# A change to a kernel

A Trainium2 kernel in Tile. Each change is traced through the code before it is run; then its result is given, and at the end why.

## The inputs

From the reference program:

~~~python
D_MODEL = 1024
BATCH = 1
SEQ = 512
DEPTH = 2
CHUNK = 64
EPS = 1e-6
NEG_INF = -1e30
N_BRANCH = 3
BR_WIDTH = 512
SGU_BLOCK = 128
SGU_GROUPS = 8
SGU_GROUP_DIM = BR_WIDTH // SGU_GROUPS
MLA_HEADS = 8
MLA_NOPE = 64
MLA_ROPE = 32
MLA_V = 64
MLA_QK = MLA_NOPE + MLA_ROPE
MLA_Q_RANK = 256
MLA_KV_RANK = 128
ROPE_BASE = 10000.0
Q_BLOCK = 128
CA_HEADS = 8
CA_HEAD_DIM = BR_WIDTH // CA_HEADS
LEFT_CHUNKS = 8
BAND = (LEFT_CHUNKS + 1) * CHUNK
REL_CLIP = 128
IN_WIDTHS = (BR_WIDTH, BR_WIDTH, BR_WIDTH,
             MLA_Q_RANK, MLA_KV_RANK, MLA_ROPE, BR_WIDTH,
             BR_WIDTH, BR_WIDTH, BR_WIDTH, BR_WIDTH,
             N_BRANCH * D_MODEL)
D_IN = sum(IN_WIDTHS)
kernel_name = "hybrid_sgu_mla_chunkattn_streaming"
_drawn_inputs = setup_inputs
def setup_inputs(seed: int = 0) -> dict:
    key = jax.random.key(seed)
    ks = jax.random.split(key, 16)
    f32 = jnp.float32
    L, D = DEPTH, D_MODEL
    nrm = lambda k, shape, s: jax.random.normal(k, shape, f32) * s
    return {
        "x": jax.random.normal(ks[0], (BATCH, SEQ, D), f32),
        "w_in": nrm(ks[1], (L, D, D_IN), D ** -0.5),
        "pre_g": 1.0 + nrm(ks[2], (L, D), 0.1),
        "post_g": 1.0 + nrm(ks[3], (L, D), 0.1),
        "sgu_ln_g": 1.0 + nrm(ks[4], (L, BR_WIDTH), 0.1),
        "sgu_ln_b": nrm(ks[5], (L, BR_WIDTH), 0.02),
        "sgu_w": nrm(ks[6], (L, SGU_GROUPS, SGU_BLOCK, SGU_BLOCK), SGU_BLOCK ** -0.5),
        "sgu_b": 1.0 + nrm(ks[7], (L, SGU_GROUPS, SGU_BLOCK), 0.1),
        "mla_q_norm_g": 1.0 + nrm(ks[8], (L, MLA_Q_RANK), 0.1),
        "mla_kv_norm_g": 1.0 + nrm(ks[9], (L, MLA_KV_RANK), 0.1),
        "mla_w_uq": nrm(ks[10], (L, MLA_Q_RANK, MLA_HEADS * MLA_QK), MLA_Q_RANK ** -0.5),
        "mla_w_ukv": nrm(ks[11], (L, MLA_KV_RANK, MLA_HEADS * (MLA_NOPE + MLA_V)), MLA_KV_RANK ** -0.5),
        "ca_rel_bias": nrm(ks[12], (L, CA_HEADS, 2 * REL_CLIP + 1), 0.5),
        "w_branch": nrm(ks[13], (L, N_BRANCH, BR_WIDTH, D), BR_WIDTH ** -0.5),
        "gate_b": nrm(ks[14], (L, N_BRANCH, D), 0.1),
        "w_out": nrm(ks[15], (L, D, D), D ** -0.5),
    }
def setup_inputs(seed=0):
    import zlib
    import numpy as np
    out = dict(_drawn_inputs(seed))
    spreads = {}
    factors = {'sgu_ln_b': 4.672, 'mla_q_norm_g': 4.733, 'mla_kv_norm_g': 2.946}
    for name, (base, spread) in spreads.items():
        noise = np.random.default_rng([zlib.crc32(name.encode()), seed]).standard_normal(out[name].shape)
        drawn = base * np.exp(spread * noise) if base else spread * noise
        out[name] = __import__('jax').numpy.asarray(drawn.astype(out[name].dtype))
    for name, factor in factors.items():
        out[name] = (out[name] * factor).astype(out[name].dtype)
    return out
~~~

## The kernel

This version passes the check below. Parts that the changes do not touch are left out, as marked.

~~~python
from contextlib import ExitStack
import concourse.bass as bass
import concourse.tile as tile
from concourse import bass_utils, mybir
from concourse.masks import make_identity
from concourse._compat import with_exitstack
F32 = mybir.dt.float32
F32R = mybir.dt.float32r
AF = mybir.ActivationFunctionType
ALU = mybir.AluOpType
AX = mybir.AxisListType
PSUM = bass.MemoryType.PSUM
P = 128
L = 2
D = 1024
S = 512
KT = D // P
TB = S // P
BW = 512
BT = BW // P
H = 8
QK = 96
NOPE = 64
ROPE = 32
HALF = ROPE // 2
# ... lines 26 to 58 stand in the diff
    x1 = dr.tile([S, D], F32, name="x1")
    ZB = 3 * PTS + 2 * P
    g_.memset(PT_h[:, ZB:ZB + P].bitcast(F32), 0.0)
    g_.memset(PT_l[:, ZB:ZB + P].bitcast(F32), 0.0)
    cnt = [0]
    def split_w(src_ap, cols, pool=True):
        raw = wp.tile([P, 1024], F32, name="wraw", tag="wraw", bufs=3)
        nc.sync.dma_start(out=raw[:, :cols], in_=src_ap)
        hi = wp.tile([P, 1024], F32R, name="whi", tag="whi", bufs=4)
        lo = wp.tile([P, 1024], F32R, name="wlo", tag="wlo", bufs=4)
        s_.copy(out=hi[:, :cols], in_=raw[:, :cols])
        e = v_
        if pool:
            cnt[0] += 1
            e = g_ if cnt[0] % 2 == 0 else v_
        e.tensor_tensor(out=lo[:, :cols], in0=raw[:, :cols], in1=f32(hi[:, :cols]), op=ALU.subtract)
        return hi, lo
    def mm3(ps, lh, ll, rh, rl, start, stop):
        t_.matmul(out=ps, lhsT=lh, rhs=rh, start=start, stop=False)
        t_.matmul(out=ps, lhsT=lh, rhs=rl, start=False, stop=False)
        t_.matmul(out=ps, lhsT=ll, rhs=rh, start=False, stop=stop)
    def main():
# ... lines 81 to 129 stand in the diff
        ps = main()
        tbs = slice(tb * P, (tb + 1) * P)
        for j, (hi, lo) in enumerate(pieces):
            for kk in range(2):
                kt = 2 * j + kk
                mm3(ps[:, :n], A_h[:, kt, tbs], A_l[:, kt, tbs],
                    hi[:, kk * n:(kk + 1) * n], lo[:, kk * n:(kk + 1) * n], kt == 0, kt == KT - 1)
        return ps
    def fm_unit(src, done):
        hi, lo = split_w(src, 1024)
        ps = main()
        for kt in range(KT):
            mm3(ps, hi[:, kt * P:(kt + 1) * P], lo[:, kt * P:(kt + 1) * P],
                A_h[:, kt, :], A_l[:, kt, :], kt == 0, kt == KT - 1)
            if kt == KT // 2 - 1:
                yield 2.56
        done(ps)
        yield 2.56
# ... lines 148 to 164 stand in the diff
                th = tmp_t()
                s_.activation(out=th, in_=ps, func=AF.Tanh, scale=0.5,
                              bias=c["gbh"][:, i * KT + m:i * KT + m + 1])
# ... lines 168 to 179 stand in the diff
            else:
                v_.scalar_tensor_tensor(out=th, in0=th, scalar=1.0, in1=pb, op0=ALU.add, op1=ALU.mult)
# ... lines 182 to 190 stand in the diff
        for tb in range(TB):
            ps = tm_unit(pv, BW, tb)
            st = sm.tile([P, 6], F32, name="bst", tag="bst")
            v_.bn_stats(out=st, in_=ps)
            mv = sm.tile([P, 2], F32, name="bmv", tag="bmv")
            v_.bn_aggr(out=mv, in_=st)
            ve = sm.tile([P, 1], F32, name="bve", tag="bve")
            g_.tensor_scalar(out=ve, in0=mv[:, 1:2], scalar1=EPS, scalar2=None, op0=ALU.add)
            r = sm.tile([P, 1], F32, name="br", tag="br")
            g_.tensor_tensor(out=r, in0=ve, in1=mhalf[:, 0:1], op=ALU.pow)
            vn = tmp_t()
# ... lines 202 to 247 stand in the diff
    def ca_qk(l, kind, p, qk):
        hi, lo = qtile("qh"), qtile("ql")
        qk[(kind, p)] = (hi, lo)
        def done(ps):
            if kind == 0:
                s_.activation(out=hi, in_=ps, func=AF.Copy, scale=0.125)
                v_.scalar_tensor_tensor(out=lo, in0=ps, scalar=0.125, in1=f32(hi), op0=ALU.mult, op1=ALU.subtract)
            else:
                split_ps(hi, lo, ps)
# ... lines 257 to 263 stand in the diff
        nn = max(n, 256)
        ps = pss.tile([P, S], F32, name="ps_s", tag="ps_s")
        qs = slice(qb * P, (qb + 1) * P)
        mm3(ps[:, :nn], qh[:, qs], ql[:, qs], kh[:, :nn], kl[:, :nn], True, True)
        return ps, n
    def norm_p(pp, n, se):
        rc = sm.tile([P, 1], F32, name="rc", tag="rc")
        v_.reciprocal(out=rc, in_=se)
        v_.tensor_scalar(out=pp[:, :n], in0=pp[:, :n], scalar1=rc, scalar2=None, op0=ALU.mult)
    def turn_p(pp, qb):
        n = (qb + 1) * P
        pt = tpsum()
        for kb in range(qb + 1):
            t_.transpose(pt[:, kb * P:(kb + 1) * P], pp[:, kb * P:(kb + 1) * P], ident)
        src = pt[:, :n].rearrange("p (k q) -> p k q", k=qb + 1)
        def dst(T):
            b = T[:, qb * P:(qb + 1) * P]
            return bass.AP(b.tensor, b.offset, [list(b.ap[0]), [PTS, qb + 1], [1, P]])
        s_.copy(out=dst(PT_h), in_=src)
        v_.tensor_tensor(out=dst(PT_l), in0=src, in1=f32(dst(PT_h)), op=ALU.subtract)
    def av(h):
        po = pso.tile([P, S], F32, name="po", tag="po")
        for kb in range(TB):
            q0 = min(kb, 2) * P
            n = S - q0
            o = kb * PTS + q0
            lv = vt[:, kb, h * P:(h + 1) * P]
            t_.matmul(out=po[:, q0:], lhsT=lv, rhs=PT_h[:, o:o + n], start=kb == 0, stop=False)
            t_.matmul(out=po[:, q0:], lhsT=lv, rhs=PT_l[:, o:o + n], start=False, stop=kb == TB - 1)
        return po
    def add_halves(po, yo, j):
# ... lines 295 to 302 stand in the diff
        return y
    def split_v(tb, hs, ps_v, nh):
        dv = vt[:, tb, hs * P:(hs + nh) * P].rearrange("p (h s c) -> p h s c", s=2, c=64)
        s_.copy(out=dv[:, :, 0, :], in_=ps_v)
        v_.tensor_tensor(out=dv[:, :, 1, :], in0=ps_v, in1=f32(dv[:, :, 0, :]), op=ALU.subtract)
    def ca_v(l):
        pc = [split_w(wtm[l, 3, j], 1024, False) for j in range(4)]
        for tb in range(TB):
            ps = tm_unit(pc, BW, tb)
# ... lines 312 to 318 stand in the diff
    def ca_p(h, qb, q, k, bias):
        b0 = (h % 2) * 64
        bs = slice(b0, b0 + 64)
        ps, n = scores(q[0][bs], q[1][bs], k[0][bs], k[1][bs], qb)
        pp = p_t(qb)
        mx = sm.tile([P, 1], F32, name="mx", tag="mx")
        v_.tensor_tensor_reduce(out=pp[:, :n], in0=ps[:, :n], in1=bias[:, S - n:S], scale=1.0, scalar=-3e38,
                                op0=ALU.add, op1=ALU.max, accum_out=mx)
        nm = sm.tile([P, 1], F32, name="nm", tag="nm")
        g_.tensor_scalar(out=nm, in0=mx, scalar1=-1.0, scalar2=None, op0=ALU.mult)
        se = sm.tile([P, 1], F32, name="se", tag="se")
        s_.activation(out=pp[:, :n], in_=pp[:, :n], func=AF.Exp, bias=nm, accum_out=se)
        norm_p(pp, n, se)
        return pp
    def mla_p(qb, q, k):
        sc = QK ** -0.5
        ps, n = scores(q[0][0:QK], q[1][0:QK], k[0][0:QK], k[1][0:QK], qb)
        v_.memset(ps[0:64, n - 64:n], NEG)
        nm = sm.tile([P, 1], F32, name="nm", tag="nm")
        v_.tensor_reduce(out=nm, in_=ps[:, :n], axis=AX.X, op=ALU.max, negate=True)
        ns = sm.tile([P, 1], F32, name="mx", tag="mx")
        g_.tensor_scalar(out=ns, in0=nm, scalar1=sc, scalar2=None, op0=ALU.mult)
        pp = p_t(qb)
        se = sm.tile([P, 1], F32, name="se", tag="se")
        s_.activation(out=pp[:, :n], in_=ps[:, :n], func=AF.Exp, bias=ns, scale=sc, accum_out=se)
        norm_p(pp, n, se)
        return pp
    def rope(e, x1_, x2_, cs, sn, view):
        ts = [tmp_t(), tmp_t()]
        tv = [view(ts[i // 2][:, (i % 2) * 256:(i % 2) * 256 + 256]) for i in range(4)]
        e.tensor_tensor(out=tv[0], in0=x1_, in1=cs, op=ALU.mult)
        e.tensor_tensor(out=tv[1], in0=x2_, in1=sn, op=ALU.mult)
        e.tensor_tensor(out=tv[2], in0=x1_, in1=sn, op=ALU.mult)
# ... lines 352 to 358 stand in the diff
        for tb in range(TB):
            ps = tm_unit(pc, 416, tb)
            ss = sm.tile([P, 4], F32, name="ss", tag="ss")
            j = tmp_t()
# ... lines 363 to 370 stand in the diff
            yield 4.2
        rope(g_, krp[:, :, 0:HALF], krp[:, :, HALF:ROPE], cos, sin,
             lambda t: t[:, 0:64].rearrange("p (a b) -> p a b", b=HALF))
    def mla_c(c, st):
        ct = []
        for k in range(3):
# ... lines 377 to 383 stand in the diff
            ct.append(y)
            yield 0.3
        st["ct"] = ct
    def mla_up(l, hh, st):
        ct, krp = st["ct"], st["krp"]
        qh, ql = split_w(wuq[l, hh], 768, False)
        kh, kl = split_w(wukv[l, hh], 512, False)
        st["v", hh] = (kh, kl)
        st["k"] = []
        for tb in range(TB):
            tbs = slice(tb * P, (tb + 1) * P)
            ps = main()
            for kt in range(2):
                mm3(ps[:, 0:384], ct[kt][0][:, tbs], ct[kt][1][:, tbs],
                    qh[:, kt * 384:(kt + 1) * 384], ql[:, kt * 384:(kt + 1) * 384], kt == 0, kt == 1)
# ... lines 399 to 405 stand in the diff
            st["k"].append(kt_)
            yield 1.3
        qv = YT[:, :, 0:384].rearrange("p t (h c) -> p t h c", c=QK)
        sh = [P, TB, 4, HALF]
        rope(v_, qv[:, :, :, NOPE:NOPE + HALF], qv[:, :, :, NOPE + HALF:QK],
             cos.unsqueeze(2).broadcast_to(sh), sin.unsqueeze(2).broadcast_to(sh),
# ... lines 412 to 424 stand in the diff
        for tb in range(TB):
            t_.transpose(pt[0:QK, tb * P:(tb + 1) * P], src[tb][:, hl * QK:(hl + 1) * QK], ident)
        hi, lo = qtile("qh"), qtile("ql")
        split_ps(hi[0:QK], lo[0:QK], pt[0:QK])
        return hi, lo
    def run(gen):
        r = None
        for r in gen:
            pass
# ... lines 434 to 609 stand in the diff
    x = np.asarray(i['x'])
    w = np.asarray(i['w_in'])
    def tm(a, n):
        K = a.shape[1]
        return a.reshape(L, K // 256, 2, P, n).transpose(0, 1, 3, 2, 4).reshape(L, K // 256, P, 2 * n)
    def fm(a):
        K, M = a.shape[1:]
        return a.reshape(L, K // P, P, M // P, P).transpose(0, 3, 2, 1, 4).reshape(L, M // P, P, K)
    r = {'x': x.reshape(S, D)}
    r['wtm'] = np.stack([tm(w[:, :, a:a + 512], 512) for a in (512, 0, 1024, 3488)], 1)
    r['wqd'] = tm(w[:, :, 1536:1952], 416)
    r['wfm'] = fm(np.concatenate([w[:, :, a:a + 512] for a in (2464, 2976, 4000, 1952)], 2))
    r['wgate'] = fm(w[:, :, 4512:])
    uq = np.asarray(i['mla_w_uq'])
    r['wuq'] = np.stack([tm(uq[:, :, h * 384:(h + 1) * 384], 384)[:, 0] for h in range(2)], 1)
# ... lines 625 to 649 stand in the diff
    import concourse.bacc as _bacc
    import concourse.tile as _tile
    from concourse import mybir as _mybir
    from concourse.bass_utils import run_bass_kernel_spmd as _run
    lay = _layout(inputs)
    nc = _bacc.Bacc("TRN2", target_bir_lowering=False, num_devices=1)
    arrays, args = {}, []
    for name in _INS:
        a = _np.ascontiguousarray(lay[name])
        arrays[f"in_{name}_dram"] = a
        args.append(nc.dram_tensor(f"in_{name}_dram", a.shape, _mybir.dt.from_np(a.dtype), kind="ExternalInput").ap())
    for i, (shape, dtype) in enumerate(_OUTS):
        dt = _mybir.dt.from_np(_np.dtype(dtype))
        args.append(nc.dram_tensor(f"out_{i}_dram", shape, dt, kind="ExternalOutput").ap())
# ... lines 664 to 667 left out
~~~

## The check

Each version is built for the chip and then run in the instruction-level simulator with its race detector on. The run must end, and the outputs must be finite and agree with the reference within bounds. A version can fail by a data race, a semaphore race, a deadlock, NaN or inf, wrong values, a read of memory that it has not written, or a refusal by the build. The simulator fills memory that was never written with NaN and refuses most reads of bytes that still belong to an earlier tile. Tile gives a tile its slot at its first write; tiles of one tag take their slots in the order in which the code first writes them, while other ready work may be reordered; a deadlock over slots is found when the kernel is built. The race detector takes semaphore waits and drains, with what follows from them, as order. Queue order serves between TensorE's matmuls and transposes, except in the row-tile case below; on another engine it does not order a compute instruction's write after an earlier compute instruction's read, whatever the distance. It also counts as data races, when nothing orders them, two engines on one PSUM bank and 32-partition quadrant, reads included; two matmuls from different row tiles of one tiling mode into one bank and quadrant; and two Pool instructions in which different Q7 cores both read or both write the same 16 partitions, the cores being counted from each operand's start partition. A wait on an engine's compute instruction covers its earlier compute instructions. Most reads of SBUF or PSUM bytes last written under another tensor's name are refused, padding included.

## Change 1, to the kernel above

~~~diff
--- before.py
+++ after.py
@@ -26,33 +26,35 @@
 EPS = 1e-6
 NEG = -1e30
 PTS = 384
+LAG = 3
+RATE = 4.0
 def f32(ap):
     return ap.bitcast(F32)
 @with_exitstack
 def trunk_kernel(ctx, tc, x, wtm, wqd, wuq, wukv, wfm, wgate, wbr, wout,
-                 pre_g, post_g, ln_g, ln_b, sgu_wt, sgu_bt, mla_g, rel, gate_b,
-                 cosd, sind, out):
+                 cols, post_g, ln_g, ln_b, sgu_wt, rel, csnd, out):
     nc = tc.nc
     v_, s_, g_, t_ = nc.vector, nc.scalar, nc.gpsimd, nc.tensor
     cst = ctx.enter_context(tc.tile_pool(name="cst", bufs=1))
     wp = ctx.enter_context(tc.tile_pool(name="wp", bufs=4))
     wk = ctx.enter_context(tc.tile_pool(name="wk", bufs=1))
     sm = ctx.enter_context(tc.tile_pool(name="sm", bufs=4))
-    psm = ctx.enter_context(tc.tile_pool(name="psm", bufs=4, space=PSUM))
+    psm = ctx.enter_context(tc.tile_pool(name="psm", bufs=3, space=PSUM))
     pss = ctx.enter_context(tc.tile_pool(name="pss", bufs=2, space=PSUM))
-    pst = ctx.enter_context(tc.tile_pool(name="pst", bufs=1, space=PSUM))
+    pst = ctx.enter_context(tc.tile_pool(name="pst", bufs=2, space=PSUM))
     pso = ctx.enter_context(tc.tile_pool(name="pso", bufs=1, space=PSUM))
     dr = ctx.enter_context(tc.tile_pool(name="dr", bufs=1, space=bass.MemoryType.DRAM))
     ident = cst.tile([P, P], F32, name="ident")
     make_identity(nc, ident)
     mhalf = cst.tile([P, 4], F32, name="mhalf")
     g_.memset(mhalf, -0.5)
-    cos = cst.tile([P, TB, HALF], F32, name="cos")
-    sin = cst.tile([P, TB, HALF], F32, name="sin")
+    csn = cst.tile([P, 2 * TB, HALF], F32, name="csn")
+    cos, sin = csn[:, 0:TB, :], csn[:, TB:2 * TB, :]
     A_h = cst.tile([P, KT, S], F32R, name="A_h")
     A_l = cst.tile([P, KT, S], F32R, name="A_l")
     mrg = cst.tile([P, KT, S], F32, name="mrg")
     YT = cst.tile([P, TB, BW], F32, name="YT")
+    X = cst.tile([P, 2 * BT, S], F32R, name="X")
     vt = cst.tile([P, TB, 2 * BW], F32R, name="vt")
     PT_h = cst.tile([P, TB * PTS + P], F32R, name="PT_h")
     PT_l = cst.tile([P, TB * PTS + P], F32R, name="PT_l")
@@ -81,49 +83,53 @@
         return psm.tile([P, S], F32, name="pm", tag="pm")
     def tpsum():
         return pst.tile([P, S], F32, name="pt", tag="pt")
-    def rstd_of(ssum, n, k):
+    def rstd_of(ssum, n):
         ms = sm.tile([P, 4], F32, name="ms", tag="ms")
-        g_.tensor_scalar(out=ms[:, :k], in0=ssum, scalar1=1.0 / n, scalar2=EPS, op0=ALU.mult, op1=ALU.add)
+        g_.tensor_scalar(out=ms[:, 0:1], in0=ssum, scalar1=1.0 / n, scalar2=EPS, op0=ALU.mult, op1=ALU.add)
         r = sm.tile([P, 4], F32, name="rs", tag="rs")
-        g_.tensor_tensor(out=r[:, :k], in0=ms[:, :k], in1=mhalf[:, :k], op=ALU.pow)
+        g_.tensor_tensor(out=r[:, 0:1], in0=ms[:, 0:1], in1=mhalf[:, 0:1], op=ALU.pow)
         return r
+    def rstd_rows(ss):
+        ms = sm.tile([P, 4], F32, name="ms", tag="ms")
+        v_.scalar_tensor_tensor(out=ms[:, 0:1], in0=ss[:, 0:1], scalar=EPS, in1=ss[:, 1:2], op0=ALU.add, op1=ALU.add)
+        r = sm.tile([P, 4], F32, name="rs", tag="rs")
+        g_.tensor_tensor(out=r[:, 0:1], in0=ms[:, 0:1], in1=mhalf[:, 0:1], op=ALU.pow)
+        return r
+    def x_rows(tb):
+        return mrg[:, 2 * tb:2 * tb + 2, :]
     def qtile(nm):
         return wk.tile([P, S], F32R, name=nm, tag="qk", bufs=8)
-    def bias_t():
-        return wk.tile([P, S], F32, name="bias", tag="bias", bufs=2)
-    def kn_t():
-        return wk.tile([P, 4 * QK], F32, name="kn", tag="kn", bufs=4)
+    def bk_t(n):
+        return wk.tile([P, n], F32, name="bk", tag="bk", bufs=4)
     def tmp_t():
-        return wk.tile([P, S], F32, name="tmp", tag="tmp", bufs=3)
+        return wk.tile([P, S], F32, name="tmp", tag="tmp", bufs=4)
     def p_t(qb):
         return wk.tile([P, (qb + 1) * P], F32, name=f"pp{qb}", tag=f"pp{qb}", bufs=1)
-    def norm_x(l, tb, xa, xb, consts):
+    def norm_x(tb, c):
+        xr = x_rows(tb)
         ss = sm.tile([P, 4], F32, name="ss", tag="ss")
         j = tmp_t()
-        s_.activation(out=j, in_=xa, func=AF.Square, accum_out=ss[:, 0:1])
-        s_.activation(out=j, in_=xb, func=AF.Square, accum_out=ss[:, 1:2])
-        sq = sm.tile([P, 4], F32, name="sq", tag="sq")
-        g_.tensor_tensor(out=sq[:, 0:1], in0=ss[:, 0:1], in1=ss[:, 1:2], op=ALU.add)
-        r = rstd_of(sq[:, 0:1], D, 1)
-        for hf, xx in enumerate((xa, xb)):
+        for hf in range(2):
+            s_.activation(out=j, in_=xr[:, hf, :], func=AF.Square, scale=D ** -0.5, accum_out=ss[:, hf:hf + 1])
+        r = rstd_rows(ss)
+        for hf in range(2):
             xs = tmp_t()
-            v_.tensor_scalar(out=xs, in0=xx, scalar1=r[:, 0:1], scalar2=None, op0=ALU.mult)
+            v_.tensor_scalar(out=xs, in0=xr[:, hf, :], scalar1=r[:, 0:1], scalar2=None, op0=ALU.mult)
             pt = tpsum()
             for k in range(4):
                 t_.transpose(pt[:, k * P:(k + 1) * P], xs[:, k * P:(k + 1) * P], ident)
             for k in range(4):
                 d = hf * 4 + k
                 sl = (slice(None), d, slice(tb * P, (tb + 1) * P))
-                pg = consts["pre"][:, d:d + 1]
+                pg = c["pre"][:, d:d + 1]
                 s_.activation(out=A_h[sl], in_=pt[:, k * P:(k + 1) * P], func=AF.Copy, scale=pg)
                 v_.scalar_tensor_tensor(out=A_l[sl], in0=pt[:, k * P:(k + 1) * P], scalar=pg,
                                         in1=f32(A_h[sl]), op0=ALU.mult, op1=ALU.subtract)
     def load_consts(l):
-        c = {}
-        for nm, src, n in (("pre", pre_g, KT), ("gb", gate_b, 3 * KT), ("sb", sgu_bt, H), ("mg", mla_g, 3)):
-            c[nm] = cst.tile([P, n], F32, name=f"c_{nm}_{l}")
-            nc.sync.dma_start(out=c[nm], in_=src[l])
-        c["gbh"] = cst.tile([P, 3 * KT], F32, name=f"c_gbh_{l}")
+        t = cst.tile([P, 4 * KT + H + 3], F32, name=f"col_{l}")
+        nc.sync.dma_start(out=t, in_=cols[l])
+        c = {"pre": t[:, 0:KT], "gb": t[:, KT:4 * KT], "sb": t[:, 4 * KT:4 * KT + H], "mg": t[:, 4 * KT + H:]}
+        c["gbh"] = cst.tile([P, 3 * KT], F32, name=f"gbh_{l}")
         g_.tensor_scalar(out=c["gbh"], in0=c["gb"], scalar1=0.5, scalar2=None, op0=ALU.mult)
         return c
     def tm_unit(pieces, n, tb):
@@ -148,17 +154,18 @@
     def split_ps(hi, lo, ps):
         s_.copy(out=hi, in_=ps)
         v_.tensor_tensor(out=lo, in0=ps, in1=f32(hi), op=ALU.subtract)
-    def silu2(ps):
+    def silu2(ps, long):
         th = tmp_t()
         s_.activation(out=th, in_=ps, func=AF.Tanh, scale=0.5)
-        zs = wk.tile([P, S], F32, name="zs", tag="zs", bufs=2)
+        zs = wk.tile([P, S], F32, name="zs", tag="zs", bufs=2) if long else th
         v_.scalar_tensor_tensor(out=zs, in0=th, scalar=1.0, in1=ps, op0=ALU.add, op1=ALU.mult)
         return zs
-    def y_pair(tag):
-        return (wk.tile([P, S], F32R, name=tag + "h", tag=tag + "h", bufs=4),
-                wk.tile([P, S], F32R, name=tag + "l", tag=tag + "l", bufs=4))
+    def yb_pair():
+        return (wk.tile([P, S], F32R, name="ybh", tag="ybh", bufs=4),
+                wk.tile([P, S], F32R, name="ybl", tag="ybl", bufs=4))
+    def x_pair(k):
+        return X[:, k, :], X[:, BT + k, :]
     def gate_units(l, c, i, ys, last):
-        brw = None
         for m in range(KT):
             ths = []
             def tanh(ps):
@@ -168,12 +175,10 @@
                 ths.append(th)
             yield from fm_unit(wgate[l, i * KT + m], tanh)
             th = ths[0]
-            if m % 2 == 0:
-                brw = split_w(wbr[l, i, m // 2], 1024)
+            bh, bl = split_w(wbr[l, i, m], BW)
             pb = main()
-            o = (m % 2) * BW
             for kt in range(BT):
-                mm3(pb, brw[0][:, o + kt * P:o + (kt + 1) * P], brw[1][:, o + kt * P:o + (kt + 1) * P],
+                mm3(pb, bh[:, kt * P:(kt + 1) * P], bl[:, kt * P:(kt + 1) * P],
                     ys[kt][0], ys[kt][1], kt == 0, kt == BT - 1)
             if i == 0:
                 v_.scalar_tensor_tensor(out=mrg[:, m, :], in0=th, scalar=1.0, in1=pb, op0=ALU.add, op1=ALU.mult)
@@ -182,9 +187,9 @@
                 e = v_ if last else g_
                 e.tensor_tensor(out=mrg[:, m, :], in0=mrg[:, m, :], in1=th, op=ALU.add)
             yield 2.56
-    def sgu_v(l, c):
-        lng = bias_t()
-        lnb = bias_t()
+    def sgu_v(l):
+        lng = wk.tile([P, S], F32, name="lng", tag="zs", bufs=2)
+        lnb = wk.tile([P, S], F32, name="lnb", tag="zs", bufs=2)
         nc.sync.dma_start(out=lng, in_=ln_g[l:l + 1, :].broadcast_to([P, BW]))
         nc.sync.dma_start(out=lnb, in_=ln_b[l:l + 1, :].broadcast_to([P, BW]))
         pv = [split_w(wtm[l, 0, j], 1024, False) for j in range(4)]
@@ -202,46 +207,46 @@
             v_.tensor_scalar(out=vn, in0=ps, scalar1=mv[:, 0:1], scalar2=r, op0=ALU.subtract, op1=ALU.mult)
             g_.tensor_tensor(out=vn, in0=vn, in1=lng, op=ALU.mult)
             g_.tensor_tensor(out=vn, in0=vn, in1=lnb, op=ALU.add)
-            s_.copy(out=vt[:, tb, 0:BW], in_=vn)
-            v_.tensor_tensor(out=vt[:, tb, BW:], in0=vn, in1=f32(vt[:, tb, 0:BW]), op=ALU.subtract)
-            yield 5.1
-    def sgu_u(l):
-        pu = [split_w(wtm[l, 1, j], 1024, False) for j in range(4)]
-        for tb in range(TB):
-            ps = tm_unit(pu, BW, tb)
-            s_.copy(out=YT[:, tb, :], in_=ps)
+            hi, lo = x_pair(tb)
+            s_.copy(out=hi, in_=vn)
+            v_.tensor_tensor(out=lo, in0=vn, in1=f32(hi), op=ALU.subtract)
             yield 5.1
     def sgu_mix(l, c):
         raw = wp.tile([P, 1024], F32, name="wraw", tag="wraw", bufs=3)
         nc.sync.dma_start(out=raw, in_=sgu_wt[l])
         g_.affine_select(out=raw.rearrange("p (g t) -> p g t", g=H), in_=raw.rearrange("p (g t) -> p g t", g=H),
                          pattern=[[0, H], [1, P]], compare_op=ALU.is_ge, fill=0.0, base=0, channel_multiplier=-1)
-        wh = wp.tile([P, 1024], F32R, name="whi", tag="whi", bufs=4)
-        wl = wp.tile([P, 1024], F32R, name="wlo", tag="wlo", bufs=4)
+        wh, wl = PT_h[:, 0:1024], PT_l[:, 0:1024]
         s_.copy(out=wh, in_=raw)
         v_.tensor_tensor(out=wl, in0=raw, in1=f32(wh), op=ALU.subtract)
         for g in range(H):
             gs = slice(g * P, (g + 1) * P)
-            ps = main()
+            cs = slice(g * 64, (g + 1) * 64)
+            ps = pss.tile([P, S], F32, name="ps_s", tag="ps_s")
             po = ps[:, 0:TB * 64].rearrange("p (b c) -> p b c", b=TB)
-            mm3(po, wh[:, gs], wl[:, gs], vt[:, :, g * 64:(g + 1) * 64], vt[:, :, BW + g * 64:BW + (g + 1) * 64],
-                True, True)
-            uu = YT[:, :, g * 64:(g + 1) * 64]
-            v_.scalar_tensor_tensor(out=uu, in0=po, scalar=c["sb"][:, g:g + 1], in1=uu, op0=ALU.add, op1=ALU.mult)
-        yield 2.6
+            mm3(po, wh[:, gs], wl[:, gs], X[:, 0:BT, cs], X[:, BT:2 * BT, cs], True, True)
+            s_.activation(out=mrg[:, 0:TB, cs], in_=po, func=AF.Identity, bias=c["sb"][:, g:g + 1])
+            if g % 4 == 3:
+                yield 1.3
+    def sgu_u(l):
+        pu = [split_w(wtm[l, 1, j], 1024, False) for j in range(4)]
+        for tb in range(TB):
+            ps = tm_unit(pu, BW, tb)
+            v_.tensor_tensor(out=mrg[:, tb, :], in0=ps, in1=mrg[:, tb, :], op=ALU.mult)
+            yield 5.1
     def sgu_z(l):
         pz = [split_w(wtm[l, 2, j], 1024, False) for j in range(4)]
         for tb in range(TB):
             ps = tm_unit(pz, BW, tb)
-            zs = silu2(ps)
-            g_.tensor_tensor(out=YT[:, tb, :], in0=YT[:, tb, :], in1=zs, op=ALU.mult)
+            zs = silu2(ps, False)
+            g_.tensor_tensor(out=mrg[:, tb, :], in0=mrg[:, tb, :], in1=zs, op=ALU.mult)
             yield 5.1
     def sgu_y(ys):
         for k in range(BT):
             pt = tpsum()
             for tb in range(TB):
-                t_.transpose(pt[:, tb * P:(tb + 1) * P], YT[:, tb, k * P:(k + 1) * P], ident)
-            y = y_pair("ya")
+                t_.transpose(pt[:, tb * P:(tb + 1) * P], mrg[:, tb, k * P:(k + 1) * P], ident)
+            y = x_pair(k)
             split_ps(y[0], y[1], pt)
             ys.append(y)
             yield 0.3
@@ -257,7 +262,7 @@
         yield from fm_unit(wfm[l, kind * 4 + p], done)
     def z_unit(l, kind, p, zd):
         def done(ps):
-            zd[p] = silu2(ps)
+            zd[p] = silu2(ps, True)
         yield from fm_unit(wfm[l, kind * 4 + p], done)
     def scores(qh, ql, kh, kl, qb):
         n = (qb + 1) * P
@@ -295,8 +300,7 @@
         tt = tmp_t()
         s_.copy(out=tt[0:64], in_=po[64:128])
         v_.tensor_tensor(out=yo[64 * j:64 * j + 64], in0=po[0:64], in1=tt[0:64], op=ALU.add)
-    def finish_y(yo, zs, tag):
-        y = y_pair(tag)
+    def finish_y(yo, zs, y):
         g_.tensor_tensor(out=yo, in0=yo, in1=zs, op=ALU.mult)
         s_.copy(out=y[0], in_=yo)
         v_.tensor_tensor(out=y[1], in0=yo, in1=f32(y[0]), op=ALU.subtract)
@@ -312,7 +316,7 @@
             split_v(tb, 0, ps.rearrange("p (h c) -> p h c", c=64), H)
             yield 5.1
     def ca_bias(l, h):
-        bias = bias_t()
+        bias = bk_t(S)
         nc.sync.dma_start(out=bias, in_=rel[l, h])
         g_.memset(bias[0:64, S - 64:S], NEG)
         return bias
@@ -352,7 +356,7 @@
         e.tensor_tensor(out=tv[3], in0=x2_, in1=cs, op=ALU.mult)
         e.tensor_tensor(out=x1_, in0=tv[0], in1=tv[1], op=ALU.subtract)
         e.tensor_tensor(out=x2_, in0=tv[2], in1=tv[3], op=ALU.add)
-    def mla_down(l, c, st):
+    def mla_down(l, st):
         pc = [split_w(wqd[l, j], 832, False) for j in range(4)]
         krp = wk.tile([P, TB, ROPE], F32, name="krp", tag="krp")
         st["krp"] = krp
@@ -363,8 +367,8 @@
             s_.activation(out=j[:, 0:256], in_=ps[:, 0:256], func=AF.Square, accum_out=ss[:, 0:1])
             s_.activation(out=j[:, 256:384], in_=ps[:, 256:384], func=AF.Square, accum_out=ss[:, 1:2])
             s_.copy(out=krp[:, tb, :], in_=ps[:, 384:416])
-            rq = rstd_of(ss[:, 0:1], 256, 1)
-            rk = rstd_of(ss[:, 1:2], 128, 1)
+            rq = rstd_of(ss[:, 0:1], 256)
+            rk = rstd_of(ss[:, 1:2], 128)
             v_.tensor_scalar(out=YT[:, tb, 0:256], in0=ps[:, 0:256], scalar1=rq[:, 0:1], scalar2=None, op0=ALU.mult)
             v_.tensor_scalar(out=YT[:, tb, 256:384], in0=ps[:, 256:384], scalar1=rk[:, 0:1], scalar2=None,
                              op0=ALU.mult)
@@ -377,7 +381,7 @@
             pt = tpsum()
             for tb in range(TB):
                 t_.transpose(pt[:, tb * P:(tb + 1) * P], YT[:, tb, k * P:(k + 1) * P], ident)
-            y = y_pair("ya")
+            y = yb_pair()
             mg = c["mg"][:, k:k + 1]
             s_.activation(out=y[0], in_=pt, func=AF.Copy, scale=mg)
             v_.scalar_tensor_tensor(out=y[1], in0=pt, scalar=mg, in1=f32(y[0]), op0=ALU.mult, op1=ALU.subtract)
@@ -399,7 +403,7 @@
             s_.copy(out=YT[:, tb, 0:384], in_=ps[:, 0:384])
             ps = main()
             mm3(ps[:, 0:256], ct[2][0][:, tbs], ct[2][1][:, tbs], kh[:, 0:256], kl[:, 0:256], True, True)
-            kt_ = kn_t()
+            kt_ = bk_t(4 * QK)
             kv = kt_.rearrange("p (h c) -> p h c", c=QK)
             s_.copy(out=kv[:, :, 0:NOPE], in_=ps[:, 0:256].rearrange("p (h c) -> p h c", c=NOPE))
             g_.tensor_copy(out=kv[:, :, NOPE:QK], in_=krp[:, tb:tb + 1, :].broadcast_to([P, 4, ROPE]))
@@ -412,13 +416,15 @@
              lambda t: t.rearrange("p (a h b) -> p a h b", h=4, b=HALF))
     def mla_v(l, hh, st):
         ct = st["ct"]
-        kh, kl = st["v", hh]
+        kh, kl = st.pop(("v", hh))
         for tb in range(TB):
             tbs = slice(tb * P, (tb + 1) * P)
             ps = main()
             mm3(ps[:, 0:256], ct[2][0][:, tbs], ct[2][1][:, tbs], kh[:, 256:512], kl[:, 256:512], True, True)
             split_v(tb, hh * 4, ps[:, 0:256].rearrange("p (h c) -> p h c", c=64), 4)
             yield 0.4
+        if hh == 1:
+            del st["ct"]
     def mla_qk(st, hl, which):
         src = st["k"] if which else [YT[:, tb, :] for tb in range(TB)]
         pt = tpsum()
@@ -434,176 +440,133 @@
         return r
     def step(gen):
         return next(gen, None)
-    xs = []
     for tb in range(TB):
-        xa, xb = qtile("xa"), qtile("xb")
-        nc.sync.dma_start(out=f32(xa), in_=x[tb * P:(tb + 1) * P, 0:512])
-        nc.sync.dma_start(out=f32(xb), in_=x[tb * P:(tb + 1) * P, 512:1024])
-        xs.append((f32(xa), f32(xb)))
+        nc.sync.dma_start(out=x_rows(tb), in_=x[tb * P:(tb + 1) * P, :].rearrange("p (a b) -> p a b", a=2))
         if tb == 0:
             cl = [load_consts(0)]
     for tb in range(TB):
-        norm_x(0, tb, *xs[tb], cl[0])
-    nc.sync.dma_start(out=cos, in_=cosd)
-    nc.sync.dma_start(out=sin, in_=sind)
-    cl.append(load_consts(1))
+        norm_x(tb, cl[0])
+    dgen = None
     for l in range(L):
         c = cl[l]
-        if l == 0:
-            vgen = sgu_v(l, c)
-        run(vgen)
         qk, zc, zb, st = {}, {}, {}, {}
         ya, yc, yb = [], [], []
-        run(ca_qk(l, 0, 0, qk))
-        run(ca_qk(l, 1, 0, qk))
-        run(sgu_u(l))
-        run(ca_qk(l, 0, 1, qk))
+        if l == 0:
+            dgen = mla_down(l, st)
+            step(dgen)
+            nc.sync.dma_start(out=csn, in_=csnd)
+            cl.append(load_consts(1))
+        else:
+            st = st1
+        run(dgen)
+        vgen = sgu_v(l)
+        step(vgen)
+        run(mla_c(c, st))
+        run(vgen)
+        run(mla_up(l, 0, st))
+        run(mla_v(l, 0, st))
+        run(z_unit(l, 3, 0, zb))
         run(sgu_mix(l, c))
-        run(ca_qk(l, 1, 1, qk))
-        run(ca_v(l))
+        bq = {(0, w): mla_qk(st, 0, w) for w in range(2)}
         ga = gate_units(l, c, 0, ya, False)
-        gc = gate_units(l, c, 2, yc, False)
+        gb = gate_units(l, c, 1, yb, False)
         def part(g, n):
             for _ in range(3 * n):
                 yield next(g)
-        def fill_c():
-            yield from sgu_z(l)
-            yield from z_unit(l, 2, 0, zc)
-            yield from sgu_y(ya)
-            yield from part(ga, 2)
-            yield from ca_qk(l, 0, 2, qk)
-            yield from ca_qk(l, 1, 2, qk)
-            yield from part(ga, 1)
-            yield from z_unit(l, 2, 1, zc)
-            yield from part(ga, 1)
-            yield from ca_qk(l, 0, 3, qk)
-            yield from ca_qk(l, 1, 3, qk)
-            yield from part(ga, 2)
-            yield from z_unit(l, 2, 2, zc)
-            yield from part(ga, 2)
-            yield from mla_down(l, c, st)
-            yield from z_unit(l, 2, 3, zc)
-            yield from mla_c(c, st)
-            yield from mla_up(l, 0, st)
-        def fill_b():
-            yield from z_unit(l, 3, 0, zb)
-            yield from mla_v(l, 0, st)
-            yield from z_unit(l, 3, 1, zb)
-            yield from part(gc, 3)
-            yield from z_unit(l, 3, 2, zb)
-            yield from part(gc, 1)
-            yield from mla_v(l, 1, st)
-            yield from part(gc, 1)
-            yield from z_unit(l, 3, 3, zb)
-            yield from gc
-        fc, fb = fill_c(), fill_b()
-        credit = [0.0]
-        def fill(g, us):
-            credit[0] += us
-            while credit[0] > 0:
-                t = next(g, None)
-                if t is None:
-                    break
-                credit[0] -= t
-        pps, bias, bq, yos = {}, {0: ca_bias(l, 0)}, {}, {}
-        up1 = None
-        for i in range(16 * TB + 3):
+        units = [(0, sgu_u(l)), (0, z_unit(l, 3, 1, zb)), (0, sgu_z(l)), (10, mla_up(l, 1, st)), (10, mla_v(l, 1, st)),
+                 (0, sgu_y(ya)), (11, z_unit(l, 3, 2, zb)), (0, part(ga, 3)), (19, z_unit(l, 3, 3, zb)),
+                 (0, part(ga, 3)), (27, ca_qk(l, 0, 0, qk)), (27, ca_qk(l, 1, 0, qk)), (0, part(ga, 1)),
+                 (31, ca_qk(l, 0, 1, qk)), (31, ca_qk(l, 1, 1, qk)), (35, ca_v(l)), (35, part(ga, 1)),
+                 (35, z_unit(l, 2, 0, zc)), (39, ca_qk(l, 0, 2, qk)), (39, ca_qk(l, 1, 2, qk)), (35, part(gb, 2)),
+                 (35, z_unit(l, 2, 1, zc)), (47, ca_qk(l, 0, 3, qk)), (47, ca_qk(l, 1, 3, qk)), (35, part(gb, 2)),
+                 (43, z_unit(l, 2, 2, zc)), (35, part(gb, 2)), (51, z_unit(l, 2, 3, zc)), (35, part(gb, 2))]
+        credit = 0.0
+        pps, bias, yo = {}, {}, None
+        NS = 16 * TB
+        for i in range(NS + LAG + 1):
             h, qb = divmod(i, TB)
-            if h < 2 * H:
-                if h < H:
-                    p = h // 2
-                    pps[i] = ca_p(h, qb, qk[(0, p)], qk[(1, p)], bias[h])
-                    if qb == 1 and h < H - 1:
-                        bias[h + 1] = ca_bias(l, h + 1)
-                else:
-                    pps[i] = mla_p(qb, bq[h - H, 0], bq[h - H, 1])
-            nb = h + 1 - H
-            if 0 <= nb < H:
-                if nb == 0:
-                    if qb == 2:
-                        run(fc)
-                    if qb == 3:
-                        bq[0, 0] = mla_qk(st, 0, 0)
-                        bq[0, 1] = mla_qk(st, 0, 1)
-                else:
-                    o = 2 if nb == 4 else 0
-                    if nb == 4 and qb == 0:
-                        up1 = mla_up(l, 1, st)
-                        step(up1)
-                        step(up1)
-                    if nb == 4 and qb == 1:
-                        run(up1)
-                    if qb == o:
-                        bq[nb, 0] = mla_qk(st, nb % 4, 0)
-                    if qb == o + 1:
-                        bq[nb, 1] = mla_qk(st, nb % 4, 1)
-            ha, qa = divmod(i - 3, TB)
-            if i >= 3 and qa == TB - 1:
+            if h < H:
+                pps[i] = mla_p(qb, bq[h, 0], bq[h, 1])
+                if qb == TB - 1:
+                    del bq[h, 0], bq[h, 1]
+            elif h < 2 * H:
+                p = (h - H) // 2
+                pps[i] = ca_p(h - H, qb, qk[(0, p)], qk[(1, p)], bias[h - H])
+                if qb == TB - 1:
+                    del bias[h - H]
+                    if h % 2 == 1:
+                        del qk[(0, p)], qk[(1, p)]
+            if H <= h + 1 < 2 * H and qb == 1:
+                bias[h + 1 - H] = ca_bias(l, h + 1 - H)
+            if h + 1 < H:
+                o = 2 if h + 1 == 4 else 0
+                if o <= qb < o + 2:
+                    bq[h + 1, qb - o] = mla_qk(st, (h + 1) % 4, qb - o)
+                    if (h + 1) % 4 == 3 and qb - o == 1:
+                        del st["k"]
+            ha, qa = divmod(i - LAG - 1, TB)
+            if i > LAG and qa == TB - 1:
                 p = (ha % H) // 2
                 if ha % 2 == 0:
-                    yos[0] = wk.tile([P, S], F32, name="yo", tag="yo", bufs=1)
-                add_halves(av(ha % H), yos[0], ha % 2)
+                    yo = wk.tile([P, S], F32, name="yo", tag="yo", bufs=1)
+                add_halves(av(ha % H), yo, ha % 2)
                 if ha % 2 == 1:
                     if ha < H:
-                        yc.append(finish_y(yos[0], zc[p], "yc"))
+                        yb.append(finish_y(yo, zb.pop(p), yb_pair()))
                     else:
-                        yb.append(finish_y(yos[0], zb[p], "ya"))
-            if 2 <= i < 16 * TB + 2:
-                turn_p(pps.pop(i - 2), (i - 2) % TB)
-            fill(fc if h < H else fb, 4.6 if h < H else 2.7)
-        run(fb)
-        run(gate_units(l, c, 1, yb, True))
+                        yc.append(finish_y(yo, zc.pop(p), x_pair(p)))
+            if LAG <= i < NS + LAG:
+                turn_p(pps.pop(i - LAG), (i - LAG) % TB)
+            credit += 5.2 if 35 <= i < 39 else RATE
+            while credit > 0 and units and units[0][0] <= i:
+                t = next(units[0][1], None)
+                if t is None:
+                    units.pop(0)
+                else:
+                    credit -= t
+        for u in units:
+            run(u[1])
+        run(gate_units(l, c, 2, yc, True))
         for m in range(KT):
             s_.activation(out=A_h[:, m, :], in_=mrg[:, m, :], func=AF.Copy, scale=0.25)
             v_.scalar_tensor_tensor(out=A_l[:, m, :], in0=mrg[:, m, :], scalar=0.25, in1=f32(A_h[:, m, :]),
                                     op0=ALU.mult, op1=ALU.subtract)
         pg = []
         for hf in range(2):
-            t = bias_t()
+            t = bk_t(S)
             nc.sync.dma_start(out=t, in_=post_g[l:l + 1, hf * 512:(hf + 1) * 512].broadcast_to([P, 512]))
             pg.append(t)
-        xsrc = x if l == 0 else x1
-        o0 = []
+        xsrc, xdst = (x, x1) if l == 0 else (x1, out)
         sss = []
-        po = [split_w(wout[l, 0, j], 1024, False) for j in range(4)]
-        for tb in range(TB):
-            ps = tm_unit(po, BW, tb)
-            ss = sm.tile([P, 4], F32, name="ss", tag="ss")
-            j = tmp_t()
-            s_.activation(out=j, in_=ps, func=AF.Square, accum_out=ss[:, 0:1])
-            o = YT[:, tb, :]
-            s_.copy(out=o, in_=ps)
-            o0.append(o)
-            sss.append(ss)
-        po = [split_w(wout[l, 1, j], 1024, False) for j in range(4)]
-        for tb in range(TB):
-            rows = slice(tb * P, (tb + 1) * P)
-            ps = tm_unit(po, BW, tb)
-            ss = sss[tb]
-            j = tmp_t()
-            s_.activation(out=j, in_=ps, func=AF.Square, accum_out=ss[:, 1:2])
-            sq = sm.tile([P, 4], F32, name="sq", tag="sq")
-            g_.tensor_tensor(out=sq[:, 0:1], in0=ss[:, 0:1], in1=ss[:, 1:2], op=ALU.add)
-            r = rstd_of(sq[:, 0:1], D, 1)
-            xn = []
-            if l < L - 1 and tb > 0:
-                norm_x(l + 1, tb - 1, *xns, cl[l + 1])
-            for hf, src in enumerate((o0[tb], ps)):
-                xt = f32(qtile("xt"))
-                nc.sync.dma_start(out=xt, in_=xsrc[rows, hf * 512:(hf + 1) * 512])
-                t = tmp_t()
-                v_.scalar_tensor_tensor(out=t, in0=src, scalar=r[:, 0:1], in1=pg[hf], op0=ALU.mult, op1=ALU.mult)
-                v_.tensor_tensor(out=xt, in0=xt, in1=t, op=ALU.add)
-                dst = x1 if l < L - 1 else out
-                nc.sync.dma_start(out=dst[rows, hf * 512:(hf + 1) * 512], in_=xt)
-                xn.append(xt)
-            xns = xn
+        for tb in range(TB):
+            nc.sync.dma_start(out=x_rows(tb), in_=xsrc[tb * P:(tb + 1) * P, :].rearrange("p (a b) -> p a b", a=2))
+        for hf in range(2):
+            po = [split_w(wout[l, hf, j], 1024, False) for j in range(4)]
+            for tb in range(TB):
+                ps = tm_unit(po, BW, tb)
+                if hf == 1 and l < L - 1 and tb > 0:
+                    norm_x(tb - 1, cl[l + 1])
+                if hf == 0:
+                    sss.append(sm.tile([P, 4], F32, name="sso", tag="sso"))
+                ss = sss[tb]
+                s_.activation(out=tmp_t(), in_=ps, func=AF.Square, scale=D ** -0.5, accum_out=ss[:, hf:hf + 1])
+                o = YT[:, tb, :] if hf == 0 else tmp_t()
+                v_.tensor_tensor(out=o, in0=ps, in1=pg[hf], op=ALU.mult)
+                if hf == 0:
+                    continue
+                r = rstd_rows(ss)
+                xr = x_rows(tb)
+                for k, src in enumerate((YT[:, tb, :], o)):
+                    v_.scalar_tensor_tensor(out=xr[:, k, :], in0=src, scalar=r[:, 0:1], in1=xr[:, k, :],
+                                            op0=ALU.mult, op1=ALU.add)
+                nc.sync.dma_start(out=xdst[tb * P:(tb + 1) * P, :].rearrange("p (a b) -> p a b", a=2), in_=xr)
         if l < L - 1:
-            vgen = sgu_v(l + 1, cl[l + 1])
-            step(vgen)
-            norm_x(l + 1, TB - 1, *xns, cl[l + 1])
-_INS = ['x', 'wtm', 'wqd', 'wuq', 'wukv', 'wfm', 'wgate', 'wbr', 'wout', 'pre_g', 'post_g', 'ln_g', 'ln_b',
-        'sgu_wt', 'sgu_bt', 'mla_g', 'rel', 'gate_b', 'cosd', 'sind']
+            st1 = {}
+            dgen = mla_down(l + 1, st1)
+            step(dgen)
+            norm_x(TB - 1, cl[l + 1])
+_INS = ['x', 'wtm', 'wqd', 'wuq', 'wukv', 'wfm', 'wgate', 'wbr', 'wout', 'cols', 'post_g', 'ln_g', 'ln_b',
+        'sgu_wt', 'rel', 'csnd']
 _OUTS = [((512, 1024), 'float32')]
 def _layout(i):
     import numpy as np
@@ -625,25 +588,24 @@
     ukv = np.asarray(i['mla_w_ukv'])
     r['wukv'] = ukv.reshape(L, P, 2, 4, 2, 64).transpose(0, 2, 1, 4, 3, 5).reshape(L, 2, P, 512)
     wb = np.asarray(i['w_branch'])
-    r['wbr'] = wb.reshape(L, 3, BT, P, 4, 2, P).transpose(0, 1, 4, 3, 5, 2, 6).reshape(L, 3, 4, P, 1024)
+    r['wbr'] = wb.reshape(L, 3, BT, P, KT, P).transpose(0, 1, 4, 3, 2, 5).reshape(L, 3, KT, P, BW)
     wo = np.asarray(i['w_out'])
     r['wout'] = np.stack([tm(wo[:, :, h * 512:(h + 1) * 512], 512) for h in range(2)], 1)
     def col(a):
         return a.reshape(L, -1, P).transpose(0, 2, 1)
-    r['pre_g'] = col(np.asarray(i['pre_g']))
+    r['cols'] = np.concatenate([col(np.asarray(i['pre_g'])), col(np.asarray(i['gate_b']).reshape(L, 3 * D)),
+                                np.asarray(i['sgu_b']).transpose(0, 2, 1), col(np.asarray(i['mla_q_norm_g'])),
+                                col(np.asarray(i['mla_kv_norm_g']))], 2)
     r['post_g'] = np.asarray(i['post_g'])
     r['ln_g'] = np.asarray(i['sgu_ln_g'])
     r['ln_b'] = np.asarray(i['sgu_ln_b'])
     r['sgu_wt'] = np.asarray(i['sgu_w']).transpose(0, 3, 1, 2).reshape(L, P, H * P)
-    r['sgu_bt'] = np.asarray(i['sgu_b']).transpose(0, 2, 1)
-    r['mla_g'] = col(np.concatenate([np.asarray(i['mla_q_norm_g']), np.asarray(i['mla_kv_norm_g'])], 1))
     d = 384 + np.arange(P)[:, None] - np.arange(S)[None, :]
     r['rel'] = np.asarray(i['ca_rel_bias'])[:, :, np.clip(d, -128, 128) + 128]
-    r['gate_b'] = col(np.asarray(i['gate_b']).reshape(L, 3 * D))
     inv = (np.float32(10000.0) ** (-np.arange(HALF, dtype=np.float32) / np.float32(HALF))).astype(np.float32)
     ang = np.arange(S, dtype=np.float32)[:, None] * inv[None, :]
-    for nm, f in (('cosd', np.cos), ('sind', np.sin)):
-        r[nm] = f(ang).astype(np.float32).reshape(TB, P, HALF).transpose(1, 0, 2)
+    r['csnd'] = np.concatenate([f(ang).astype(np.float32).reshape(TB, P, HALF).transpose(1, 0, 2)
+                                for f in (np.cos, np.sin)], 1)
     return r
 def kernel(**inputs):
     import numpy as _np
~~~

### Trace

1. The diff hunk by hunk.
 - Constants `LAG = 3`, `RATE = 4.0`; inputs merged into `cols` and `csnd`; PSUM `psm` 4→3, `pst` 1→2; `cos`/`sin` become slices of `csn`; new `X` [P,8,512] F32R.
 - `rstd_rows`, `x_rows` (mrg as x storage), `bk_t` (tag bk, 4 bufs) for bias and kn, `tmp` 3→4, `norm_x` and `load_consts` rewritten.
 - `silu2(ps, long)`, `yb_pair`, `x_pair`, `gate_units` with one `split_w` per m.
 - SGU: v goes to `X`, mix weights to `PT_h`/`PT_l`, mixed result to `mrg`.
 - `finish_y` takes its pair; `mla_down`, `mla_c`, `mla_up`, `mla_v` get new tags and deletions.
 - Main loop: MLA heads first, then CA, with a gated unit list; new output tail.
 - `_layout`: `wbr`, `cols`, `csnd`.

2. Space. PSUM: 3+2+2+1 = 8 banks, all of them. SBUF cst: ident 512, mhalf 32, csn 512, A_h/A_l/mrg/X/vt 5×16384 = 81920, YT 8192, PT 2×6656 = 13312, col 2×192, gbh 2×96, giving 105056. wp: 12288+16384+16384 = 45056. wk: qk 16384, bk 8192, tmp 8192, pp 5120, zs 4096, ybh and ybl 16384, krp 512, yo 2048, giving 60928. sm: 12 tags × 4 × 32 = 1536. The sum is 212576, against about 212,800. The earlier kernel's wk was 77312 and its cst lacked `X` (16384); 77312−60928 = 16384, and `sso` replaces `sq`, so the total is unchanged. It fits.

3. Layout. `wbr` is reshaped to (L,3,BT,P,KT,P) and transposed (0,1,4,3,2,5): row p, column bt·128+q, for each m. `bh[:, kt*P:(kt+1)*P]` is thus the right lhsT. `cols` holds 8+24+8+2+1 = 43 columns, matching `4 * KT + H + 3` and the four slices. `csnd` is [P,8,16], cos first. `_INS` has the order of the parameters. These close.

4. Norm. Square with `scale=D ** -0.5` sums x²/1024 per half; `rstd_rows` adds EPS and both halves, then pow −0.5. This equals the old mean plus EPS. The scalar_tensor_tensor reads two SBUF columns from partition 0, both written by accumulators. Fine.

5. Does `PT_h[:, 0:1024]` for the mix weights damage the zero block? `ZB` = 3·384+256 = 1408, so the zeros lie in 1408..1535, untouched. `av` reads 0..511, 512..895, 1024..1279 and 1408..1663. `turn_p` writes 0; 128, 512; 256, 640, 1024; 384, 768, 1152, 1536. Every non-zero block is rewritten before the first `av` at i=7. Closed.

6. SGU. `X[:, 0:BT, cs]` is [P,4,64] F32R, 256 columns of output inside one ps_s bank. ScalarE's Identity adds `sb` per partition into `mrg[:, 0:TB, cs]`; `sgu_u` multiplies by u, `sgu_z` by (tanh+1)·z, and `sgu_y` transposes. This is the old product in another order of factors. x in `mrg` was last read by `norm_x`, which precedes `sgu_mix` in code in both layers. `sgu_y` rewrites `X` after the mix has read it, and `ga` writes `mrg` only after `sgu_y` in the list.

7. Do the units arrive in time? Supply after iteration i is 4(i+1), plus 1.2 for each of i=35..38. Before `mla_up(l, 1)` stand 20.4+5.12+20.4 = 45.92. At i=10 (44) consumption reaches 45.92. At i=11 (48) two `mla_up` steps run, to 48.52. At i=12 (52) the last two reach 51.12, and since credit is still positive, the following `next` emits the final `rope`; `mla_v` then starts. `bq[4]` reads YT and k at i=14,15. That is in time by one iteration. The last YT read of the first half is at i=8 and the last `st["k"]` read at i=9, before gate 10.

8. Onward. At i=13 `mla_v` and `sgu_y` end. zb[2] is done at i=14, zb[3] at i=21 (needed at 27 and 35). The first six `ga` steps of m end at i=26. ca_qk pair 0 is done at i=29 (needed 32), pair 1 at i=33 (needed 40). At i=34 consumption is 138.40 and the gate at 35 blocks. `ca_v` then runs to 148.6, 153.7, 158.8 at i=35, 36, 37; the first CA `av` is at i=39. `ga` ends at i=39. zc[0] is done at i=41 (needed 43), pair 2 at i=43 (needed 48), zc[1] at i=48 (needed 51), pair 3 at i=51 (needed 56), zc[2] at i=56 (needed 59), zc[3] at i=61 (needed 67). No key is missing.

9. Could `ca_v` overwrite `vt` while MLA still needs it? The last MLA `av` is ha=7, at i=35, and stands above the filling code in that iteration. Gate 35 closes it. `X`: yc[0] is written at i=43, after `ga` finished reading `ya` at i=39. Closed.

10. Slots, tag qk, 8. bq[0] and bq[1] fill it; each further head comes after the head two before it ended. Pair 0 starts at i=27 after bq[6]'s last `mla_p`, alongside bq[7]. Pair 1 is written at i=32–33, after bq[7] ended at 31. Pair 2 follows i=39 and pair 3 follows i=47. Never more than eight are live.

11. Slots, tag zs, 2. lng and lnb end with `sgu_v`; then zb[0], zb[1]; zb[2] after i=11 consumed zb[0]; zb[3] after 19; zc[0], zc[1] after 35; zc[2] after 43; zc[3] after 51. Tag yb, 4: three ct pairs plus yb[0] at i=11; yb[1] at i=19 follows `mla_v`'s end at 13. `gb` begins after yb[3] at i=35. Tag bk, 4: the second kn set ends at i=25 and bias[0] comes at i=29. No cycle over slots appears.

12. pp tags have one buffer. Index i is turned at i+3 and rewritten at i+4, so it is free. `av` stands above `turn_p`: at i=7 head 0 is multiplied before head 1's first turn overwrites PT. The loop's last trips: `turn_p(63)` at i=66, `av(15)` at i=67, and range(68) includes both.

13. Weight slots, 4. `mla_down` holds four pieces over `norm_x(TB - 1)`, which splits nothing; `sgu_v` holds four over `mla_c`, likewise. `mla_up` holds two pairs until the adjacent `mla_v`. psm: at most one `fm_unit` bank stays open over a yield, and the loop body between uses pss, pst and pso. tmp: one `th` stays live over a yield, plus short ones. Closed.

14. Tail. A_h/A_l take mrg before x is loaded into it. `norm_x(tb - 1)` overwrites only token columns already read by the hf=1 unit tb−1, and xr there is finished. `sso` has four tiles for four live sums. `mla_down(l+1)` writes YT after the residuals have read it. `x1` is written before layer 1 loads it; Tile orders these. DRAM and mrg views are both [128,2,512].

15. Bank conflicts and Pool. The Square and the pg product read one PSUM bank from ScalarE and VectorE; the Trainium skill's PSUM page makes read against read a collision, but both are accesses to one tile, which Tile's bank tracker serializes. New Pool operands all start at partition 0 and lie in SBUF.

16. Weighing: no fault found. The riskiest access is the YT read by `mla_qk` for head 4 at i=14, closed by the `rope` emitted at i=12; next is the exact-fit SBUF total, equal to the earlier one. The forecast is a pass.

Verdict before the run: it passes the check (chance of passing: 90 in 100).

### Result

The version passed the check.

## Why change 1 passed

A near version deadlocked:

~~~text
DeadlockException: Deadlock detected!
Tile wraw_sgu_z_1209 (needed by I-1210, InstDMACopy from kernel.py::75) is waiting for a slot of tag 'wraw' of pool 'wp' (bufs=3); all of that tag's slots are held by wraw_fm_unit_969, wraw_sgu_z_1197, wraw_sgu_z_1203.
Tile whi_fm_unit_971 (needed by I-973, InstTensorCopy from kernel.py::78) is waiting for a slot of tag 'whi' of pool 'wp' (bufs=4); all of that tag's slots are held by whi_sgu_u_897, whi_sgu_u_903, whi_sgu_u_909, whi_sgu_u_915.
[cut]
~~~

From that version to this one (the hunks that bear on the fault; 4 others are left out):

~~~diff
--- before.py
+++ after.py
@@ -64,17 +64,10 @@
     g_.memset(PT_l[:, ZB:ZB + P].bitcast(F32), 0.0)
     cnt = [0]
-    before = {}
-    def in_order(kind, ins):
-        if kind in before:
-            tc.add_manual_dep(ins.ins, before[kind].ins.name,
-                              mybir.DependencyInfo(mybir.DependencyClass.NoSync, mybir.DependencyReason.DATA),
-                              reason="order of weights")
-        before[kind] = ins
     def split_w(src_ap, cols, pool=True):
-        raw = wp.tile([P, 1024], F32, name="wraw_"+__import__('sys')._getframe(1).f_code.co_name, tag="wraw", bufs=3)
-        in_order("raw", nc.sync.dma_start(out=raw[:, :cols], in_=src_ap))
-        hi = wp.tile([P, 1024], F32R, name="whi_"+__import__('sys')._getframe(1).f_code.co_name, tag="whi", bufs=4)
+        raw = wp.tile([P, 1024], F32, name="wraw", tag="wraw", bufs=3)
+        nc.sync.dma_start(out=raw[:, :cols], in_=src_ap)
+        hi = wp.tile([P, 1024], F32R, name="whi", tag="whi", bufs=4)
         lo = wp.tile([P, 1024], F32R, name="wlo", tag="wlo", bufs=4)
-        in_order("hi", s_.copy(out=hi[:, :cols], in_=raw[:, :cols]))
+        s_.copy(out=hi[:, :cols], in_=raw[:, :cols])
         e = v_
         if pool:
@@ -184,10 +176,8 @@
             yield from fm_unit(wgate[l, i * KT + m], tanh)
             th = ths[0]
-            if m % 2 == 0:
-                brw = split_w(wbr[l, i, m // 2], 1024)
+            bh, bl = split_w(wbr[l, i, m], BW)
             pb = main()
-            o = (m % 2) * BW
             for kt in range(BT):
-                mm3(pb, brw[0][:, o + kt * P:o + (kt + 1) * P], brw[1][:, o + kt * P:o + (kt + 1) * P],
+                mm3(pb, bh[:, kt * P:(kt + 1) * P], bl[:, kt * P:(kt + 1) * P],
                     ys[kt][0], ys[kt][1], kt == 0, kt == BT - 1)
             if i == 0:
@@ -481,30 +471,14 @@
         ga = gate_units(l, c, 0, ya, False)
         gb = gate_units(l, c, 1, yb, False)
-        def fill_gen():
-            yield from sgu_u(l)
-            yield from sgu_z(l)
-            yield from sgu_y(ya)
-            yield from ga
-            yield from gb
-        fg = fill_gen()
-        ev = [(1, 5, lambda: z_unit(l, 3, 1, zb)),
-              (9, 11, lambda: mla_up(l, 1, st)),
-              (12, 13, lambda: mla_v(l, 1, st)),
-              (14, 17, lambda: z_unit(l, 3, 2, zb)),
-              (22, 25, lambda: z_unit(l, 3, 3, zb)),
-              (28, 29, lambda: ca_qk(l, 0, 0, qk)),
-              (29, 30, lambda: ca_qk(l, 1, 0, qk)),
-              (32, 33, lambda: ca_qk(l, 0, 1, qk)),
-              (33, 34, lambda: ca_qk(l, 1, 1, qk)),
-              (35, 38, lambda: ca_v(l)),
-              (39, 40, lambda: z_unit(l, 2, 0, zc)),
-              (41, 42, lambda: ca_qk(l, 0, 2, qk)),
-              (42, 43, lambda: ca_qk(l, 1, 2, qk)),
-              (45, 46, lambda: z_unit(l, 2, 1, zc)),
-              (49, 50, lambda: ca_qk(l, 0, 3, qk)),
-              (50, 51, lambda: ca_qk(l, 1, 3, qk)),
-              (53, 54, lambda: z_unit(l, 2, 2, zc)),
-              (60, 61, lambda: z_unit(l, 2, 3, zc))]
-        live = []
+        def part(g, n):
+            for _ in range(3 * n):
+                yield next(g)
+        units = [(0, sgu_u(l)), (0, z_unit(l, 3, 1, zb)), (0, sgu_z(l)), (10, mla_up(l, 1, st)), (10, mla_v(l, 1, st)),
+                 (0, sgu_y(ya)), (11, z_unit(l, 3, 2, zb)), (0, part(ga, 3)), (19, z_unit(l, 3, 3, zb)),
+                 (0, part(ga, 3)), (27, ca_qk(l, 0, 0, qk)), (27, ca_qk(l, 1, 0, qk)), (0, part(ga, 1)),
+                 (31, ca_qk(l, 0, 1, qk)), (31, ca_qk(l, 1, 1, qk)), (35, ca_v(l)), (35, part(ga, 1)),
+                 (35, z_unit(l, 2, 0, zc)), (39, ca_qk(l, 0, 2, qk)), (39, ca_qk(l, 1, 2, qk)), (35, part(gb, 2)),
+                 (35, z_unit(l, 2, 1, zc)), (47, ca_qk(l, 0, 3, qk)), (47, ca_qk(l, 1, 3, qk)), (35, part(gb, 2)),
+                 (43, z_unit(l, 2, 2, zc)), (35, part(gb, 2)), (51, z_unit(l, 2, 3, zc)), (35, part(gb, 2))]
         credit = 0.0
         pps, bias, yo = {}, {}, None
@@ -544,19 +518,13 @@
             if LAG <= i < NS + LAG:
                 turn_p(pps.pop(i - LAG), (i - LAG) % TB)
-            credit += RATE
-            live += [[b, g()] for a, b, g in ev if a == i]
-            for e in list(live):
-                while i == e[0] or credit > 0:
-                    t = next(e[1], None)
-                    if t is None:
-                        live.remove(e)
-                        break
+            credit += 5.2 if 35 <= i < 39 else RATE
+            while credit > 0 and units and units[0][0] <= i:
+                t = next(units[0][1], None)
+                if t is None:
+                    units.pop(0)
+                else:
                     credit -= t
-            while credit > 0:
-                t = next(fg, None)
-                if t is None:
-                    break
-                credit -= t
-        run(fg)
+        for u in units:
+            run(u[1])
         run(gate_units(l, c, 2, yc, True))
         for m in range(KT):
~~~

The easiest place to break is the `whi`/`wlo` tag with `bufs=4`: `sgu_u`, `sgu_z` and `ca_v` each hold four pieces until their last `tb`. `units` keeps this safe. `while credit > 0 and units and units[0][0] <= i:` advances only the head, and `units.pop(0)` comes only after it is exhausted, so no other unit splits a weight meanwhile. The work above the fill in each iteration splits none.

The near version did interleave. At i=0 `fg` emitted one `sgu_u` step of 5.1, and at i=1 `z_unit(l, 3, 1, zb)` started with three `tb` still to come. The message fits: `whi_fm_unit_971` waits while the four `whi_sgu_u` tiles hold every slot, and `wraw_fm_unit_969` in turn keeps `wraw_sgu_z_1209` waiting. What stopped the rest of `sgu_u` is cut; likely its next `pm` tile stood behind that of `fm_unit` in the tag's write order.

The split per m in `gate_units` guards a second spot: `ca_v` runs after seven m of `ga`, and the old `brw`, kept from m=6 for m=7, would have been a fifth holder (not run).

The deciding rule, same-tag first writes in code order, comes from the stated check; the held slots come from the message.

On a chip. No chip run of this version is shown, and a pass in the simulator leaves that open.

The trace in hindsight. The forecast was right. Steps 7 and 8 carry it: the supply and consumption recount to 45.92, 51.12, 138.40 and 158.8, and the iterations named agree with the code. Step 13 reached the right tag and clears `mla_down`, `sgu_v` and `mla_up`, but it never says that a paused `sgu_u`, `sgu_z` or `ca_v` cannot be joined by another split, nor why `gate_units` now splits each m; the main risk is therefore closed only in part.

Step 16 is false in "exact-fit SBUF total": step 2's 212576 leaves about 250 bytes below the limit of about 212,800. The pass settles the space, slot and key-order doubts of steps 2 and 7 to 13.

To carry over. When generators that hold weight tiles across yields are rescheduled, count the tiles of each tag that every paused generator holds, and check that no other generator first writes that tag before the paused one finishes unless a slot is spare.
